# A change to a kernel

A Trainium2 kernel in Tile for eight cores. Each change is traced through the code before it is run; then its result is given, and at the end why.

## The inputs

From the reference program:

~~~python
D_MODEL = 1024
BATCH = 1
SEQ = 512
DEPTH = 1
MEM_LEN = 256
MOBA_HEADS = 8
MOBA_HEAD_DIM = 64
MOBA_BLOCK = 256
MOBA_TOPK = 3
FOX_HEADS = 8
FOX_HEAD_DIM = 64
MEM_HEADS = 4
MEM_HEAD_DIM = 128
Q_BLOCK = 128
ROPE_THETA = 500000.0
ROPE_FRACTION_DIV = 4
N_BRANCHES = 3
D_FF = ((-((-8 * D_MODEL) // 3)) + 255) // 256 * 256
NORM_EPS = 1e-6
MOBA_WIDTH = MOBA_HEADS * MOBA_HEAD_DIM
FOX_WIDTH = FOX_HEADS * FOX_HEAD_DIM
MEM_WIDTH = MEM_HEADS * MEM_HEAD_DIM
IN_SIZES = (MOBA_WIDTH,) * 3 + (FOX_WIDTH,) * 3 + (FOX_HEADS, MEM_WIDTH) + (D_MODEL,) * N_BRANCHES
D_IN = sum(IN_SIZES)
kernel_name = "hybrid_moba_fox_memory_layer"
_drawn_inputs = setup_float32
def setup_float32(seed: int = 0) -> dict:
    key = jax.random.key(0)
    ks = jax.random.split(key, 24)
    L = DEPTH
    def normal(k, shape, scale):
        return jax.random.normal(k, shape, jnp.float32) * scale
    def gain(k, shape):
        return 1.0 + 0.1 * jax.random.normal(k, shape, jnp.float32)
    return {
        "x": normal(ks[0], (BATCH, SEQ, D_MODEL), 1.0),
        "mem": normal(ks[1], (BATCH, MEM_LEN, D_MODEL), 1.0),
        "g_mix": gain(ks[2], (L, D_MODEL)),
        "w_in": normal(ks[3], (L, D_MODEL, D_IN), D_MODEL ** -0.5),
        "b_forget": 4.0 + 0.5 * jax.random.normal(ks[4], (L, FOX_HEADS), jnp.float32),
        "g_q_moba": gain(ks[5], (L, MOBA_HEAD_DIM)),
        "g_k_moba": gain(ks[6], (L, MOBA_HEAD_DIM)),
        "g_q_fox": gain(ks[7], (L, FOX_HEAD_DIM)),
        "g_k_fox": gain(ks[8], (L, FOX_HEAD_DIM)),
        "g_q_mem": gain(ks[9], (L, MEM_HEAD_DIM)),
        "g_k_mem": gain(ks[10], (L, MEM_HEAD_DIM)),
        "g_mem": gain(ks[11], (L, D_MODEL)),
        "w_mem_kv": normal(ks[12], (L, D_MODEL, 2 * MEM_WIDTH), D_MODEL ** -0.5),
        "w_br_moba": normal(ks[13], (L, MOBA_WIDTH, D_MODEL), MOBA_WIDTH ** -0.5),
        "w_br_fox": normal(ks[14], (L, FOX_WIDTH, D_MODEL), FOX_WIDTH ** -0.5),
        "w_br_mem": normal(ks[15], (L, MEM_WIDTH, D_MODEL), MEM_WIDTH ** -0.5),
        "w_out": normal(ks[16], (L, D_MODEL, D_MODEL), D_MODEL ** -0.5),
        "g_ffn": gain(ks[17], (L, D_MODEL)),
        "w_gate": normal(ks[18], (L, D_MODEL, D_FF), D_MODEL ** -0.5),
        "w_up": normal(ks[19], (L, D_MODEL, D_FF), D_MODEL ** -0.5),
        "w_down": normal(ks[20], (L, D_FF, D_MODEL), D_FF ** -0.5),
    }
def setup_float32(seed=0):
    import zlib
    import numpy as np
    out = dict(_drawn_inputs(seed))
    spreads = {}
    factors = {'g_q_moba': 5.983,
     'g_k_moba': 5.891,
     'g_q_fox': 4.584,
     'g_k_fox': 4.977,
     'g_q_mem': 8.0,
     'g_k_mem': 8.0,
     'g_mem': 6.234}
    for name, (base, spread) in spreads.items():
        noise = np.random.default_rng([zlib.crc32(name.encode()), seed]).standard_normal(out[name].shape)
        drawn = base * np.exp(spread * noise) if base else spread * noise
        out[name] = jnp.asarray(drawn.astype(out[name].dtype))
    for name, factor in factors.items():
        out[name] = (out[name] * factor).astype(out[name].dtype)
    return out
def setup_inputs():
    return {k: jnp.asarray(v).astype(jnp.bfloat16) for k, v in setup_float32(0).items()}
~~~

## The kernel

This version passes the check below. Lines that stand in the diff are not repeated here, as marked.

~~~python
from contextlib import ExitStack
import ml_dtypes
import numpy as np
from concourse import mybir, bass
bf = mybir.dt.bfloat16
f32 = mybir.dt.float32
AF = mybir.ActivationFunctionType
OP = mybir.AluOpType
AX = mybir.AxisListType
G = [list(range(8))]
ALL = ("core_a", "core_b", "hbm")
EPS = 1e-6
def input_shard_spec():
    return {
        "w_br_moba": (None, None, ALL),
        "w_br_fox": (None, None, ALL),
        "w_br_mem": (None, None, ALL),
        "w_out": (None, None, ALL),
        "w_gate": (None, None, ALL),
        "w_up": (None, None, ALL),
# ... lines 21 to 26 stand in the diff
    out = outs[0]
    pid = nc.sync.partition_id()
    pidv = nc.vector.partition_id()
    S.preload_act_table_set("natural_log_exp_and_others")
    def after(a, *bs):
        for b in bs:
            tc.add_manual_dep(a.ins, b.ins.name, mybir.DependencyInfo(mybir.DependencyClass.NoSync, mybir.DependencyReason.DATA),
                              reason="engine order")
    ii = np.arange(128)
    cb = np.zeros((128, 5, 128), np.float32)
    cb[:, 0] = np.eye(128)
    cb[:, 1] = (ii[:, None] <= ii[None, :]) * -1.0
    cb[:, 2] = -1.0
    cb[:, 3] = (ii[None, :] > ii[:, None]) * -1e30
    cb[:, 4] = 2 * np.eye(128)
    inv = 1.0 / (500000.0 ** (np.arange(8) * 2.0 / 16))
    ang = (np.arange(512)[:, None] * inv[None, :])
    cf = np.zeros((128, 2, 4, 16), np.float32)
    for t in range(4):
        a = ang[t * 128:(t + 1) * 128]
        cf[:, 0, t] = np.concatenate([np.cos(a), np.cos(a)], 1)
        cf[:, 1, t] = np.concatenate([np.sin(a), -np.sin(a)], 1)
    cbd = nc.inline_tensor(cb.reshape(128, 640).astype(ml_dtypes.bfloat16))
    cfd = nc.inline_tensor(cf.reshape(128, 128))
    es = ExitStack()
    sb = es.enter_context(tc.sbuf_pool(name="sb", bufs=1))
    wk = es.enter_context(tc.sbuf_pool(name="wk", bufs=2))
    pbig = es.enter_context(tc.psum_pool(name="pbig", bufs=2))
    ptp = es.enter_context(tc.psum_pool(name="ptp", bufs=3))
    py = es.enter_context(tc.psum_pool(name="py", bufs=1))
    yall = [sb.tile([128, 8, 256], bf, name=f"yall{c}") for c in range(2)]
    ycall = sb.tile([128, 8, 256], bf, name="ycall")
    mall = [sb.tile([128, 8, 256], bf, name=f"ma{c}") for c in range(2)]
    x2all = [sb.tile([128, 8, 256], bf, name=f"xa{c}") for c in range(2)]
    drs = [sb.tile([128, 8, 128], bf, name=f"dr{rt}") for rt in range(4)]
    fas = [sb.tile([128, 8, 128], bf, name=f"fa{rt}") for rt in range(4)]
    every = [*yall, ycall, *mall, *x2all, *drs, *fas]
    cc = es.enter_context(tc.collective(replica_groups=G, shared_outs=[e[:] for e in every], sems=len(every)))
    left = list(cc.sems)
    def bcast(dst, src, pat, kind="repeat"):
        r = left.pop(0)
        inc = cc.remote_dma_broadcast_einops(dst, src, remote_sem=r, **{kind: pat})
        cc.wait_inc(r, inc, acquire=[dst])
    cbt = sb.tile([128, 5, 128], bf, name="cbt")
    S.dma_start(out=cbt[:].rearrange("p a b -> p (a b)"), in_=cbd[:, :])
# ... lines 72 to 92 stand in the diff
    S.dma_start(out=grope[:, 0, :], in_=ins["g_q_moba"][0:1, 0:16].to_broadcast([128, 16]))
    S.dma_start(out=grope[:, 1, :], in_=ins["g_k_moba"][0:1, 0:16].to_broadcast([128, 16]))
    grB = sb.tile([10, 128], bf, name="grB")
    P.dma_start(out=grB[0:1, 64:128], in_=ins["g_q_moba"][0:1, :])
    P.dma_start(out=grB[0:1, 0:64], in_=ins["g_q_fox"][0:1, :])
    P.dma_start(out=grB[1:2, 64:128], in_=ins["g_k_moba"][0:1, :])
    P.dma_start(out=grB[1:2, 0:64], in_=ins["g_k_fox"][0:1, :])
    P.dma_start(out=grB[2:10, :], in_=ins["g_ffn"][0].rearrange("(k p) -> k p", p=128))
    gmemb = sb.tile([128, 2, 128], bf, name="gmemb")
    P.dma_start(out=gmemb[:, 0, :], in_=ins["g_q_mem"][0:1, :].to_broadcast([128, 128]))
# ... lines 103 to 118 stand in the diff
                          in_=w[0, :, bass.ds(pid * 128 + 3592 + 1024 * b, 128)].rearrange("(k p) c -> p k c", p=128))
    wbr = sb.tile([128, 8, 128], bf, name="wbr")
    nc.sync.dma_start(out=wbr[64:128], in_=ins["w_br_moba"][0].rearrange("(r d) c -> d r c", d=64))
    nc.sync.dma_start(out=wbr[0:64], in_=ins["w_br_fox"][0].rearrange("(r d) c -> d r c", d=64))
    wbc = sb.tile([128, 4, 128], bf, name="wbc")
    nc.sync.dma_start(out=wbc[:], in_=ins["w_br_mem"][0].rearrange("(r d) c -> d r c", d=128))
    xo = sb.tile([128, 4, 128], bf, name="xo")
    nc.sync.dma_start(out=xo[:], in_=x[0, :, bass.ds(pid * 128, 128)].rearrange("(t p) c -> p t c", p=128))
    wo = sb.tile([128, 8, 128], bf, name="wo")
    nc.sync.dma_start(out=wo[:], in_=ins["w_out"][0].rearrange("(r d) c -> d r c", d=128))
    wgu = sb.tile([128, 2, 8, 352], bf, name="wgu")
    nc.sync.dma_start(out=wgu[:, 0], in_=ins["w_gate"][0].rearrange("(k p) c -> p k c", p=128))
    nc.sync.dma_start(out=wgu[:, 1], in_=ins["w_up"][0].rearrange("(k p) c -> p k c", p=128))
# ... lines 132 to 141 stand in the diff
    V.memset(sel[32:33, :], 1.0)
    cka = sb.tile([33, 512], bf, name="cka")
    V.memset(cka[:], 0.0)
    halfp = sb.tile([128, 1], f32, name="halfp")
    V.memset(halfp[:], -0.5)
    epst = sb.tile([128, 1], f32, name="epst")
# ... lines 148 to 169 stand in the diff
        for tab, k in ((ropeC, 0), (ropeS, 1)):
            P.tensor_tensor(tab[:, :, i, :], cft[:, k, :, :], grope[:, i, :].unsqueeze(1).to_broadcast([128, 4, 16]), OP.mult)
# ... lines 172 to 177 stand in the diff
    def stats(i, src):
        sq = wk.tile([128, 1024], bf, name="sqj")
        S.activation(sq[:], src, AF.Square, accum_out=stat[:, i, 0:1])
    def rstat(i, n):
# ... lines 182 to 402 stand in the diff
    rb = sb.tile([128, 4], bf, name="rb")
    V.tensor_copy(rb[:], stat[:, 0:4, 1])
    rbp = ptp.tile([128, 512], f32, name="rbp", tag="tp")
    for t in range(4):
# ... lines 407 to 414 stand in the diff
        for k in range(8):
# ... lines 416 to 425 stand in the diff
        zc = py.tile([128, 256], f32, name="zc", tag="y")
        for r in range(8):
            for h in range(2):
                T.matmul(z[:, h, 0:256], lhsT=wbr[h * 64:h * 64 + 64, r, :], rhs=yall[c][h * 64:h * 64 + 64, r, :],
                         start=(r == 0), stop=(r == 7))
        for r in range(4):
            T.matmul(zc[:], lhsT=wbc[:, r, :], rhs=ycall[:, 2 * r + c, :], start=(r == 0), stop=(r == 3))
        m = [wk.tile([128, 256], bf, name=f"m{b}") for b in range(3)]
        for b, zz in ((0, z[:, 1, 0:256]), (1, z[:, 0, 0:256]), (2, zc[:])):
            V.scalar_tensor_tensor(m[b][:], th[:, b, c * 256:c * 256 + 256], 1.0, zz, OP.add, OP.mult)
        V.tensor_tensor(m[0][:], m[0][:], m[1][:], OP.add)
# ... lines 437 to 442 stand in the diff
            T.matmul(xp[:, t * 128:t * 128 + 128], lhsT=xo[:, 2 * c + t, :], rhs=id2, start=(t == 0), stop=False)
        for r in range(8):
            T.matmul(xp[:], lhsT=wo[:, r, :], rhs=mall[c][:, r, :], start=False, stop=(r == 7))
# ... lines 446 to 493 stand in the diff
~~~

## The check

Each version is built for the chip and then run in the instruction-level simulator with its race detector on. The run must end, and the outputs must be finite and agree with the reference within bounds. A version can fail by a data race, a semaphore race, a deadlock, NaN or inf, wrong values, a read of memory that it has not written, or a refusal by the build. The simulator fills memory that was never written with NaN and refuses most reads of bytes that still belong to an earlier tile. Tile gives a tile its slot at its first write; tiles of one tag take their slots in the order in which the code first writes them, while other ready work may be reordered; a deadlock over slots is found when the kernel is built.

## Change 1, to the kernel above

~~~diff
--- before.py
+++ after.py
@@ -21,6 +21,9 @@
         "w_down": (None, ALL, None),
     }
 def kernel(tc, ins, outs):
+    with tc.manual_schedule():
+        _body(tc, ins, outs)
+def _body(tc, ins, outs):
     nc = tc.nc
     V, S, P, T = nc.vector, nc.scalar, nc.gpsimd, nc.tensor
     x, mem, w = ins["x"], ins["mem"], ins["w_in"]
@@ -72,21 +75,37 @@
     idb, tri, triones, msk, id2 = cbt[:, 0, :], cbt[:, 1, :], cbt[:, 1:3, :], cbt[:, 3, :], cbt[:, 4, :]
     m1 = cbt[:, 2, :]
     xs = [sb.tile([128, 1024], bf, name=f"xs{t}") for t in range(4)]
-    for t in (0, 1):
+    ms = [sb.tile([128, 1024], bf, name=f"ms{t}") for t in range(2)]
+    wq = sb.tile([128, 8, 386], bf, name="wq")
+    V.memset(wq[:, :, 385:386], 0.0)
+    wmk = sb.tile([128, 8, 128], bf, name="wmk")
+    wmv = sb.tile([128, 8, 128], bf, name="wmv")
+    wc = sb.tile([128, 8, 128], bf, name="wc")
+    h2 = pid // 2
+    def cols(src, o, n):
+        return src[0, :, bass.ds(o, n)].rearrange("(k p) c -> p k c", p=128)
+    def load_x(t):
         nc.sync.dma_start(out=xs[t][:], in_=x[0, 128 * t:128 * t + 128, :])
+    def load_m(t):
+        nc.sync.dma_start(out=ms[t][:], in_=mem[0, 128 * t:128 * t + 128, :])
+    load_x(0)
+    nc.sync.dma_start(out=wmk[:], in_=cols(ins["w_mem_kv"], h2 * 128, 128))
+    for b in range(2):
+        for j in range(3):
+            nc.sync.dma_start(out=wq[:, :, (1 - b) * 192 + j * 64:(1 - b) * 192 + j * 64 + 64],
+                              in_=cols(w, pid * 64 + (b * 3 + j) * 512, 64))
+        if b == 0:
+            nc.sync.dma_start(out=wq[:, :, 384:385], in_=cols(w, pid + 3072, 1))
+    load_x(1)
+    nc.sync.dma_start(out=wc[:], in_=cols(w, h2 * 128 + 3080, 128))
+    load_x(2)
+    load_m(0)
+    load_x(3)
+    load_m(1)
+    nc.sync.dma_start(out=wmv[:], in_=cols(ins["w_mem_kv"], h2 * 128 + 512, 128))
     grA = sb.tile([16, 128], bf, name="grA")
     S.dma_start(out=grA[0:8, :], in_=ins["g_mix"][0].rearrange("(k p) -> k p", p=128))
     S.dma_start(out=grA[8:16, :], in_=ins["g_mem"][0].rearrange("(k p) -> k p", p=128))
-    wq = sb.tile([128, 8, 386], bf, name="wq")
-    for b in range(2):
-        for j in range(3):
-            nc.sync.dma_start(
-                out=wq[:, :, (1 - b) * 192 + j * 64:(1 - b) * 192 + j * 64 + 64],
-                in_=w[0, :, bass.ds(pid * 64 + (b * 3 + j) * 512, 64)].rearrange("(k p) c -> p k c", p=128))
-        if b == 0:
-            nc.sync.dma_start(out=wq[:, :, 384:385], in_=w[0, :, bass.ds(pid + 3072, 1)].rearrange("(k p) c -> p k c", p=128))
-    for t in (2, 3):
-        nc.sync.dma_start(out=xs[t][:], in_=x[0, 128 * t:128 * t + 128, :])
     cft = sb.tile([128, 2, 4, 16], f32, name="cft")
     S.dma_start(out=cft[:].rearrange("p a b c -> p (a b c)"), in_=cfd[:, :])
     grope = sb.tile([128, 2, 16], bf, name="grope")
@@ -103,16 +122,6 @@
     P.dma_start(out=gmemb[:, 1, :], in_=ins["g_k_mem"][0:1, :].to_broadcast([128, 128]))
     bfo = sb.tile([128, 1], bf, name="bfo")
     nc.sync.dma_start(out=bfo[:], in_=ins["b_forget"][0:1, bass.ds(pid, 1)].to_broadcast([128, 1]))
-    h2 = pid // 2
-    wmk = sb.tile([128, 8, 128], bf, name="wmk")
-    wmv = sb.tile([128, 8, 128], bf, name="wmv")
-    wc = sb.tile([128, 8, 128], bf, name="wc")
-    ms = [sb.tile([128, 1024], bf, name=f"ms{t}") for t in range(2)]
-    nc.sync.dma_start(out=wmk[:], in_=ins["w_mem_kv"][0, :, bass.ds(h2 * 128, 128)].rearrange("(k p) c -> p k c", p=128))
-    nc.sync.dma_start(out=wc[:], in_=w[0, :, bass.ds(h2 * 128 + 3080, 128)].rearrange("(k p) c -> p k c", p=128))
-    for t in range(2):
-        nc.sync.dma_start(out=ms[t][:], in_=mem[0, 128 * t:128 * t + 128, :])
-    nc.sync.dma_start(out=wmv[:], in_=ins["w_mem_kv"][0, :, bass.ds(h2 * 128 + 512, 128)].rearrange("(k p) c -> p k c", p=128))
     wg = sb.tile([128, 8, 384], bf, name="wg")
     for b in range(3):
         nc.sync.dma_start(out=wg[:, :, b * 128:b * 128 + 128],
@@ -132,10 +141,10 @@
     wdn = sb.tile([128, 3, 1024], bf, name="wdn")
     nc.sync.dma_start(out=wdn[:, 0:2, :], in_=ins["w_down"][0, 0:256, :].rearrange("(k p) c -> p k c", p=128))
     nc.sync.dma_start(out=wdn[0:96, 2, :], in_=ins["w_down"][0, 256:352, :])
+    wz = sb.tile([128, 512], bf, name="wz")
+    V.memset(wz[:], 0.0)
     ones = sb.tile([128, 1], bf, name="ones")
     V.memset(ones[:], 1.0)
-    wz = sb.tile([128, 512], bf, name="wz")
-    V.memset(wz[:], 0.0)
     sel = sb.tile([33, 128], bf, name="sel")
     V.memset(sel[:], 0.0)
     V.memset(sel[0:1, :], 1.0)
@@ -148,22 +157,15 @@
     V.memset(epst[:], EPS)
     one1 = sb.tile([128, 1], f32, name="one1")
     V.memset(one1[:], 1.0)
-    dummy = pbig.tile([128, 2, 512], f32, name="big")
-    for i in range(16):
-        T.matmul(dummy[:, i % 2, :], lhsT=wz[:, 0:128], rhs=wz[:], start=True, stop=True)
+    def warm(n):
+        d = py.tile([128, 512], f32, name="dummy", tag="y")
+        for _ in range(n):
+            T.matmul(d[:], lhsT=wz[:, 0:128], rhs=wz[:], start=True, stop=True)
+    warm(9)
     gT = sb.tile([128, 26], f32, name="gT")
     gps = py.tile([128, 16], bf, name="gps", tag="y")
     T.transpose(gps[:], grA[:], idb[0:16, 0:16])
     V.tensor_copy(gT[:, 0:16], gps[:])
-    gps2 = py.tile([128, 10], bf, name="gps2", tag="y")
-    T.transpose(gps2[:], grB[:], idb[0:10, 0:10])
-    V.tensor_copy(gT[:, 16:26], gps2[:])
-    gqc = sb.tile([128, 1], f32, name="gqc")
-    V.tensor_scalar(gqc[:], gT[:, 16:17], 0.125, None, OP.mult)
-    V.memset(gqc[64:80, :], 0.125)
-    gkc = sb.tile([128, 1], f32, name="gkc")
-    V.tensor_copy(gkc[:], gT[:, 17:18])
-    V.memset(gkc[64:80, :], 1.0)
     ropeC = sb.tile([128, 4, 2, 16], f32, name="ropeC")
     ropeS = sb.tile([128, 4, 2, 16], f32, name="ropeS")
     for i in range(2):
@@ -172,6 +174,8 @@
     gqk = sb.tile([128, 128], f32, name="gqk")
     P.tensor_tensor(gqk[:], gmemb[:, 0, :], gmemb[:, 1, :], OP.mult)
     P.tensor_scalar(gqk[:], gqk[:], 128 ** -0.5, None, OP.mult)
+    gqc = sb.tile([128, 1], f32, name="gqc")
+    gkc = sb.tile([128, 1], f32, name="gkc")
     stat = sb.tile([128, 8, 3], f32, name="stat")
     xT = sb.tile([128, 4, 8, 128], bf, name="xT")
     mT = sb.tile([128, 2, 8, 128], bf, name="mT")
@@ -182,221 +186,314 @@
         V.tensor_scalar(stat[:, i:i + n, 2], stat[:, i:i + n, 0], EPS / 1024, EPS * EPS, OP.mult, OP.add)
         S.activation(stat[:, i:i + n, 1], stat[:, i:i + n, 0], AF.Ln, bias=epst[:], scale=1.0 / 1024)
         S.activation(stat[:, i:i + n, 1], stat[:, i:i + n, 1], AF.Exp, scale=-0.5)
-    def transp(dst, src):
+    def transp(dst, src, on_act):
         tp = ptp.tile([128, 8, 128], bf, name="tp")
         for k in range(8):
             T.transpose(tp[:, k, :], src[:, k * 128:k * 128 + 128], idb)
-        S.copy(dst[:, 0:4, :], tp[:, 0:4, :])
-        V.tensor_copy(dst[:, 4:8, :], tp[:, 4:8, :])
-    for t in (0, 1):
-        transp(xT[:, t], xs[t])
-        stats(t, xs[t][:])
-    rstat(0, 2)
-    gTb = sb.tile([128, 8], bf, name="gTb")
-    V.tensor_copy(gTb[:], gps[:, 0:8])
-    for o, n in ((192, 64), (256, 64), (320, 64), (384, 1), (0, 64), (64, 64), (128, 64)):
-        V.tensor_tensor(wq[:, :, o:o + n], wq[:, :, o:o + n], gTb[:].unsqueeze(2).to_broadcast([128, 8, n]), OP.mult)
+        if on_act:
+            S.copy(dst, tp[:])
+        else:
+            V.tensor_copy(dst, tp[:])
     qT = [sb.tile([128, 2, 128], bf, name=f"qT{t}") for t in range(2)]
     kT = sb.tile([128, 4, 128], bf, name="kT")
     vv = [sb.tile([128, 2, 64], bf, name=f"vv{t}") for t in range(4)]
     lfh = sb.tile([128, 4], bf, name="lfh")
     lfl = sb.tile([128, 4], bf, name="lfl")
-    def proj(p):
-        pj = pbig.tile([128, 2, 512], f32, name="big")
-        for i in range(2):
+    ymf = [sb.tile([128, 256], bf, name=f"ymf{c}") for c in range(2)]
+    def heads(pj, i):
+        return pj[:, i, 0:384].rearrange("p (b c) -> p b c", b=2)
+    class Pair:
+        def __init__(self, p):
+            self.p = p
+            self.pj = pbig.tile([128, 2, 512], f32, name="big")
+        def proj(self, i):
             for k in range(8):
-                T.matmul(pj[:, i, 0:385], lhsT=xT[:, 2 * p + i, k, :], rhs=wq[:, k, 0:385], start=(k == 0), stop=(k == 7))
-        sq = wk.tile([128, 8, 64], f32, name="sqq")
-        ss = wk.tile([128, 2, 4], f32, name="ss")
-        qk = wk.tile([128, 2, 2, 2, 64], bf, name="qk")
-        S.activation(sq[:].rearrange("p (t b s) d -> p t b (s d)", t=2, b=2),
-                     pj[:, :, 0:384].rearrange("p t (b c) -> p t b c", b=2)[:, :, :, 0:128], AF.Square)
-        V.tensor_reduce(ss[:].rearrange("p t a -> p (t a)"), sq[:], axis=AX.X, op=OP.add)
-        V.scalar_tensor_tensor(ss[:], ss[:], 1.0 / 64, stat[:, 2 * p:2 * p + 2, 2].unsqueeze(2).to_broadcast([128, 2, 4]),
-                               OP.mult, OP.add)
-        sc = wk.tile([128, 2, 4], f32, name="sc")
-        S.activation(sc[:], ss[:], AF.Ln)
-        S.activation(sc[:], sc[:], AF.Exp, scale=-0.5)
-        for i in range(2):
-            V.tensor_tensor(qk[:, i].rearrange("p s b d -> p b s d"),
-                            pj[:, i, 0:384].rearrange("p (b c) -> p b c", b=2)[:, :, 0:128].rearrange("p b (s d) -> p b s d", s=2),
-                            sc[:, i].rearrange("p (b s) -> p b s", b=2).unsqueeze(3).to_broadcast([128, 2, 2, 64]), OP.mult)
-        ra = wk.tile([128, 2, 2, 2, 16], f32, name="ra")
-        xr = qk[:, :, :, 1, 0:16]
-        V.tensor_tensor(ra[:, 0], xr, ropeC[:, 2 * p:2 * p + 2], OP.mult)
-        V.tensor_tensor(ra[:, 1], xr, ropeS[:, 2 * p:2 * p + 2], OP.mult)
-        V.tensor_tensor(qk[:, :, :, 1, 0:8], ra[:, 0, :, :, 0:8], ra[:, 1, :, :, 8:16], OP.add)
-        V.tensor_tensor(qk[:, :, :, 1, 8:16], ra[:, 0, :, :, 8:16], ra[:, 1, :, :, 0:8], OP.add)
-        tq = ptp.tile([128, 2, 2, 128], bf, name="tq", tag="tp")
-        for s in range(2):
+                T.matmul(self.pj[:, i, 0:385], lhsT=xT[:, 2 * self.p + i, k, :], rhs=wq[:, k, 0:385],
+                         start=(k == 0), stop=(k == 7))
+        def norm(self):
+            p, pj = self.p, self.pj
+            ps = slice(2 * p, 2 * p + 2)
+            sq = wk.tile([128, 8, 64], f32, name="sqq")
+            ss = wk.tile([128, 2, 4], f32, name="ss")
+            S.activation(sq[:].rearrange("p (t b s) d -> p t b (s d)", t=2, b=2),
+                         pj[:, :, 0:384].rearrange("p t (b c) -> p t b c", b=2)[:, :, :, 0:128], AF.Square)
+            V.tensor_reduce(ss[:].rearrange("p t a -> p (t a)"), sq[:], axis=AX.X, op=OP.add)
+            V.scalar_tensor_tensor(ss[:], ss[:], 1.0 / 64, stat[:, ps, 2].unsqueeze(2).to_broadcast([128, 2, 4]), OP.mult, OP.add)
+            self.sc = wk.tile([128, 2, 4], f32, name="sc")
+            S.activation(self.sc[:], ss[:], AF.Ln)
+            S.activation(self.sc[:], self.sc[:], AF.Exp, scale=-0.5)
+            self.z = wk.tile([128, 2], f32, name="z")
+            self.fa = wk.tile([128, 2], f32, name="fa")
+            V.tensor_tensor(self.z[:], pj[:, :, 384], stat[:, ps, 1], OP.mult)
+            V.tensor_tensor(self.z[:], self.z[:], bfo[:].to_broadcast([128, 2]), OP.add)
+            V.scalar_tensor_tensor(self.fa[:], self.z[:], -1.0, self.z[:], OP.mult, OP.min)
+        def scale(self):
+            p, pj, sc = self.p, self.pj, self.sc
+            self.qk = qk = wk.tile([128, 2, 2, 2, 64], bf, name="qk")
             for i in range(2):
-                T.transpose(tq[:, s, i, :], qk[:, i, s].rearrange("p b d -> p (b d)"), idb)
-        S.activation(qT[p][:], tq[:, 0], AF.Copy, scale=gqc[:])
-        V.tensor_scalar(kT[:, 2 * p:2 * p + 2, :], tq[:, 1], gkc[:], None, OP.mult)
-        z = wk.tile([128, 2], f32, name="z")
-        fa = wk.tile([128, 2], f32, name="fa")
-        V.tensor_tensor(z[:], pj[:, :, 384], stat[:, 2 * p:2 * p + 2, 1], OP.mult)
-        V.tensor_tensor(z[:], z[:], bfo[:].to_broadcast([128, 2]), OP.add)
-        V.scalar_tensor_tensor(fa[:], z[:], -1.0, z[:], OP.mult, OP.min)
-        S.activation(fa[:], fa[:], AF.Exp)
-        S.activation(fa[:], fa[:], AF.Ln, bias=one1[:])
-        V.scalar_tensor_tensor(fa[:], z[:], 0.0, fa[:], OP.min, OP.subtract)
-        V.tensor_copy(lfh[:, 2 * p:2 * p + 2], fa[:])
-        V.tensor_tensor(lfl[:, 2 * p:2 * p + 2], fa[:], lfh[:, 2 * p:2 * p + 2], OP.subtract)
-        for i in range(2):
-            S.activation(vv[2 * p + i][:], pj[:, i, 0:384].rearrange("p (b c) -> p b c", b=2)[:, :, 128:192], AF.Copy,
-                         scale=stat[:, 2 * p + i, 1:2])
-        ck = py.tile([33, 2, 128], f32, name="ck", tag="y")
-        steps = [(t_, m1, 2) for t_ in range(2 * p)] + [(2 * p, None, 2), (2 * p + 1, tri, 1)]
-        n = 0
-        for t_, rhs, wd in steps:
-            for l in (lfh, lfl):
-                lhs = l[:, t_:t_ + 1].to_broadcast([128, 33])
-                if rhs is None:
-                    T.matmul(ck[:], lhsT=lhs, rhs=triones, start=(n == 0), stop=False)
-                elif wd == 2:
-                    T.matmul(ck[:], lhsT=lhs, rhs=rhs.unsqueeze(1).to_broadcast([128, 2, 128]), start=(n == 0), stop=False)
+                V.tensor_tensor(qk[:, i].rearrange("p s b d -> p b s d"),
+                                heads(pj, i)[:, :, 0:128].rearrange("p b (s d) -> p b s d", s=2),
+                                sc[:, i].rearrange("p (b s) -> p b s", b=2).unsqueeze(3).to_broadcast([128, 2, 2, 64]), OP.mult)
+            ra = wk.tile([128, 2, 2, 2, 16], f32, name="ra")
+            xr = qk[:, :, :, 1, 0:16]
+            V.tensor_tensor(ra[:, 0], xr, ropeC[:, 2 * p:2 * p + 2], OP.mult)
+            V.tensor_tensor(ra[:, 1], xr, ropeS[:, 2 * p:2 * p + 2], OP.mult)
+            V.tensor_tensor(qk[:, :, :, 1, 0:8], ra[:, 0, :, :, 0:8], ra[:, 1, :, :, 8:16], OP.add)
+            V.tensor_tensor(qk[:, :, :, 1, 8:16], ra[:, 0, :, :, 8:16], ra[:, 1, :, :, 0:8], OP.add)
+            S.activation(self.fa[:], self.fa[:], AF.Exp)
+            S.activation(self.fa[:], self.fa[:], AF.Ln, bias=one1[:])
+            for i in range(2):
+                S.activation(vv[2 * p + i][:], heads(pj, i)[:, :, 128:192], AF.Copy, scale=stat[:, 2 * p + i, 1:2])
+        def turn(self):
+            p, qk, fa, z = self.p, self.qk, self.fa, self.z
+            tk = ptp.tile([128, 2, 128], bf, name="tk", tag="tp")
+            tq = ptp.tile([128, 2, 128], bf, name="tq", tag="tp")
+            for s, d in ((1, tk), (0, tq)):
+                for i in range(2):
+                    T.transpose(d[:, i, :], qk[:, i, s].rearrange("p b d -> p (b d)"), idb)
+            V.scalar_tensor_tensor(fa[:], z[:], 0.0, fa[:], OP.min, OP.subtract)
+            V.tensor_copy(lfh[:, 2 * p:2 * p + 2], fa[:])
+            V.tensor_tensor(lfl[:, 2 * p:2 * p + 2], fa[:], lfh[:, 2 * p:2 * p + 2], OP.subtract)
+            V.tensor_scalar(kT[:, 2 * p:2 * p + 2, :], tk[:], gkc[:], None, OP.mult)
+            S.activation(qT[p][:], tq[:], AF.Copy, scale=gqc[:])
+        def cums(self):
+            p = self.p
+            ck = py.tile([33, 2, 128], f32, name="ck", tag="y")
+            n = 0
+            for t_ in range(2 * p + 2):
+                for l in (lfh, lfl):
+                    lhs = l[:, t_:t_ + 1].to_broadcast([128, 33])
+                    if t_ < 2 * p:
+                        T.matmul(ck[:], lhsT=lhs, rhs=m1.unsqueeze(1).to_broadcast([128, 2, 128]), start=(n == 0), stop=False)
+                    elif t_ == 2 * p:
+                        T.matmul(ck[:], lhsT=lhs, rhs=triones, start=(n == 0), stop=False)
+                    else:
+                        T.matmul(ck[:, 1, :], lhsT=lhs, rhs=tri, start=False, stop=(l is lfl))
+                    n += 1
+            c0 = slice(256 * p, 256 * p + 256)
+            ckf = ck[:].rearrange("p a b -> p (a b)")
+            tb = wk.tile([33, 256], bf, name="tb")
+            S.copy(tb[32:33], ckf[32:33])
+            S.copy(cka[0:1, c0], ckf[0:1])
+            V.tensor_tensor(cka[32:33, c0], ckf[32:33], tb[32:33], OP.subtract)
+    class Attn:
+        def __init__(self, t):
+            self.t, self.n = t, 128 * (t + 1)
+        def scores(self):
+            t, n = self.t, self.n
+            self.s = s = pbig.tile([128, 2, 512], f32, name="big")
+            for h in range(2):
+                T.matmul(s[:, h, 0:n], lhsT=qT[t // 2][h * 64:h * 64 + 64, t % 2, :],
+                         rhs=kT[h * 64:h * 64 + 64, 0:t + 1, :].rearrange("p a b -> p (a b)"), start=True, stop=False)
+            for h in range(2):
+                T.matmul(s[:, h, n - 128:n], lhsT=idb, rhs=msk, start=False, stop=(h == 1))
+            T.matmul(s[:, 0, 0:n], lhsT=sel[:], rhs=cka[:, 0:n], start=False, stop=True)
+        def soft(self):
+            n, s = self.n, self.s
+            nm = wk.tile([128, 2], f32, name="nm")
+            V.tensor_reduce(nm[:], s[:, :, 0:n], axis=AX.X, op=OP.max, negate=True)
+            rs = wk.tile([128, 2], f32, name="rs")
+            self.pr = wk.tile([128, 2, 512], bf, name="pr")
+            for h in range(2):
+                S.activation(self.pr[:, h, 0:n], s[:, h, 0:n], AF.Exp, bias=nm[:, h:h + 1], accum_out=rs[:, h:h + 1])
+            self.rs = rs
+        def diag(self):
+            ri = wk.tile([128, 2], f32, name="ri")
+            V.reciprocal(ri[:], self.rs[:])
+            self.dg = wk.tile([128, 2, 128], bf, name="dg")
+            for h in range(2):
+                V.tensor_scalar(self.dg[:, h, :], idb, ri[:, h:h + 1], None, OP.mult)
+        def turn(self):
+            t = self.t
+            self.pts = [wk.tile([128, 4, 128], bf, name=f"pts{h}") for h in range(2)]
+            for h in range(2):
+                pt = ptp.tile([128, 4, 128], f32, name="pt", tag="tp")
+                for j in range(t + 1):
+                    T.matmul(pt[:, j, :], lhsT=self.pr[:, h, j * 128:j * 128 + 128], rhs=self.dg[:, h, :], start=True, stop=True)
+                if h == 0:
+                    S.copy(self.pts[h][:, 0:t + 1, :], pt[:, 0:t + 1, :])
                 else:
-                    T.matmul(ck[:, 1, :], lhsT=lhs, rhs=rhs, start=False, stop=(l is lfl))
-                n += 1
-        c0 = slice(256 * p, 256 * p + 256)
-        ckf = ck[:].rearrange("p a b -> p (a b)")
-        tb = wk.tile([33, 256], bf, name="tb")
-        S.copy(cka[0:1, c0], ckf[0:1])
-        S.copy(tb[32:33], ckf[32:33])
-        V.tensor_tensor(cka[32:33, c0], ckf[32:33], tb[32:33], OP.subtract)
-    proj(0)
-    for t in (2, 3):
-        transp(xT[:, t], xs[t])
-        stats(t, xs[t][:])
-    rstat(2, 2)
-    proj(1)
-    ymf = [sb.tile([128, 256], bf, name=f"ymf{c}") for c in range(2)]
-    last_exp = []
-    def attn(t):
-        n = 128 * (t + 1)
-        s = pbig.tile([128, 2, 512], f32, name="big")
-        for h in range(2):
-            T.matmul(s[:, h, 0:n], lhsT=qT[t // 2][h * 64:h * 64 + 64, t % 2, :],
-                     rhs=kT[h * 64:h * 64 + 64, 0:t + 1, :].rearrange("p a b -> p (a b)"), start=True, stop=False)
-        T.matmul(s[:, 0, 0:n], lhsT=sel[:], rhs=cka[:, 0:n], start=False, stop=False)
-        for h in range(2):
-            T.matmul(s[:, h, n - 128:n], lhsT=idb, rhs=msk, start=False, stop=True)
-        nm = wk.tile([128, 2], f32, name="nm")
-        V.tensor_reduce(nm[:], s[:, :, 0:n], axis=AX.X, op=OP.max, negate=True)
-        rs = wk.tile([128, 2], f32, name="rs")
-        pr = wk.tile([128, 2, 512], bf, name="pr")
-        for h in range(2):
-            last_exp.append(S.activation(pr[:, h, 0:n], s[:, h, 0:n], AF.Exp, bias=nm[:, h:h + 1], accum_out=rs[:, h:h + 1]))
-        ri = wk.tile([128, 2], f32, name="ri")
-        V.reciprocal(ri[:], rs[:])
-        dg = wk.tile([128, 2, 128], bf, name="dg")
-        for h in range(2):
-            V.tensor_scalar(dg[:, h, :], idb, ri[:, h:h + 1], None, OP.mult)
-        y = py.tile([128, 128], f32, name="y")
-        for h in range(2):
-            pt = ptp.tile([128, 4, 128], f32, name="pt", tag="tp")
-            for j in range(t + 1):
-                T.matmul(pt[:, j, :], lhsT=pr[:, h, j * 128:j * 128 + 128], rhs=dg[:, h, :], start=True, stop=True)
-            pts = wk.tile([128, 4, 128], bf, name=f"pts{h}")
-            if h == 0:
-                S.copy(pts[:, 0:t + 1, :], pt[:, 0:t + 1, :])
-            else:
-                V.tensor_copy(pts[:, 0:t + 1, :], pt[:, 0:t + 1, :])
-            for j in range(t + 1):
-                T.matmul(y[h * 64:h * 64 + 64, :], lhsT=vv[j][:, h, :], rhs=pts[:, j, :], start=(j == 0), stop=(j == t))
-        V.tensor_copy(ymf[t // 2][:, (t % 2) * 128:(t % 2) * 128 + 128], y[:])
+                    V.tensor_copy(self.pts[h][:, 0:t + 1, :], pt[:, 0:t + 1, :])
+        def pv(self):
+            t = self.t
+            y = py.tile([128, 128], f32, name="y")
+            for h in range(2):
+                for j in range(t + 1):
+                    T.matmul(y[h * 64:h * 64 + 64, :], lhsT=vv[j][:, h, :], rhs=self.pts[h][:, j, :], start=(j == 0), stop=(j == t))
+            V.tensor_copy(ymf[t // 2][:, (t % 2) * 128:(t % 2) * 128 + 128], y[:])
     wkl = sb.tile([128, 8, 128], bf, name="wkl")
     wcl = sb.tile([128, 8, 128], bf, name="wcl")
     wkh = sb.tile([128, 8, 128], bf, name="wkh")
     wch = sb.tile([128, 8, 128], bf, name="wch")
     xhT = sb.tile([128, 2, 8, 128], bf, name="xhT")
     ftmp = sb.tile([128, 8, 128], f32, name="ftmp")
-    for src, go, hi, lo in ((wmk, 8, wkh, wkl), (wc, 0, wch, wcl)):
-        P.tensor_tensor(ftmp[:], src[:], gT[:, go:go + 8].unsqueeze(2).to_broadcast([128, 8, 128]), OP.mult)
-        for k in range(8):
-            V.tensor_scalar(hi[:, k, :], src[:, k, :], gT[:, go + k:go + k + 1], None, OP.mult)
+    def fold(src, go, hi, lo):
+        gb = gT[:, go:go + 8].unsqueeze(2).to_broadcast([128, 8, 128])
+        if lo is None:
+            P.tensor_tensor(hi[:], src[:], gb, OP.mult)
+            return
+        P.tensor_tensor(ftmp[:], src[:], gb, OP.mult)
+        P.tensor_copy(hi[:], ftmp[:])
         P.tensor_tensor(lo[:], ftmp[:], hi[:], OP.subtract)
     hv = pidv % 2
     mv = sb.tile([128, 2, 128], bf, name="mv")
-    qkc = sb.tile([128, 2, 4, 128], bf, name="qkc")
-    def memproj():
-        V.tensor_copy(xhT[:], xT[:, bass.ds(hv * 2, 2)])
-        V.tensor_copy(stat[:, 6:8, :], stat[:, bass.ds(hv * 2, 2), :])
-        for t in range(2):
-            transp(mT[:, t], ms[t])
-            stats(4 + t, ms[t][:])
-        rstat(4, 2)
-        for k in range(8):
-            V.tensor_scalar(wmv[:, k, :], wmv[:, k, :], gT[:, 8 + k:9 + k], None, OP.mult)
-        pj = pbig.tile([128, 2, 4, 128], f32, name="bigm", tag="big")
-        for i in (2, 3, 0, 1):
+    qkh = sb.tile([128, 4, 128], bf, name="qkh")
+    qkl = sb.tile([128, 4, 128], bf, name="qkl")
+    kqh = sb.tile([128, 4, 128], bf, name="kqh")
+    kql = sb.tile([128, 4, 128], bf, name="kql")
+    yc = sb.tile([128, 256], bf, name="yc")
+    class Mem:
+        def start(self):
+            self.pj = pbig.tile([128, 2, 4, 128], f32, name="bigm", tag="big")
+        def proj(self, i):
             src, hi, lo = (xhT[:, i - 2], wch, wcl) if i > 1 else (mT[:, i], wkh, wkl)
             for k in range(8):
-                T.matmul(pj[:, 0, i, :], lhsT=src[:, k, :], rhs=hi[:, k, :], start=(k == 0), stop=False)
-                T.matmul(pj[:, 0, i, :], lhsT=src[:, k, :], rhs=lo[:, k, :], start=False, stop=(k == 7))
-        for i in range(2):
+                T.matmul(self.pj[:, 0, i, :], lhsT=src[:, k, :], rhs=hi[:, k, :], start=(k == 0), stop=False)
+                T.matmul(self.pj[:, 0, i, :], lhsT=src[:, k, :], rhs=lo[:, k, :], start=False, stop=(k == 7))
+        def projv(self, i):
             for k in range(8):
-                T.matmul(pj[:, 1, i, :], lhsT=mT[:, i, k, :], rhs=wmv[:, k, :], start=(k == 0), stop=(k == 7))
-        sq = wk.tile([128, 4, 128], f32, name="sqm")
-        S.activation(sq[:], pj[:, 0], AF.Square)
-        ss = wk.tile([128, 4], f32, name="ssm")
-        V.tensor_reduce(ss[:], sq[:], axis=AX.X, op=OP.add)
-        V.scalar_tensor_tensor(ss[:], ss[:], 1.0 / 128, stat[:, 4:8, 2], OP.mult, OP.add)
-        sc = wk.tile([128, 4], f32, name="scm")
-        S.activation(sc[:], ss[:], AF.Ln)
-        S.activation(sc[:], sc[:], AF.Exp, scale=-0.5)
-        qf = wk.tile([128, 4, 128], f32, name="qf")
-        for i in range(2):
-            V.scalar_tensor_tensor(qf[:, i], pj[:, 0, i], sc[:, i:i + 1], gqk[:], OP.mult, OP.mult)
-        V.tensor_tensor(qf[:, 2:4], pj[:, 0, 2:4], sc[:, 2:4].unsqueeze(2).to_broadcast([128, 2, 128]), OP.mult)
-        for i in range(2):
-            S.activation(mv[:, i], pj[:, 1, i], AF.Copy, scale=stat[:, 4 + i, 1:2])
-        S.copy(qkc[:, 0], qf[:])
-        V.tensor_tensor(qkc[:, 1], qf[:], qkc[:, 0], OP.subtract)
-    yc = sb.tile([128, 256], bf, name="yc")
-    def memattn():
-        tk = ptp.tile([128, 2, 4, 128], bf, name="tk", tag="tp")
-        for l in range(2):
-            for i in range(4):
-                T.transpose(tk[:, l, i, :], qkc[:, l, i, :], idb)
-        kq = sb.tile([128, 2, 4, 128], bf, name="kq")
-        S.copy(kq[:, 0], tk[:, 0])
-        V.tensor_copy(kq[:, 1], tk[:, 1])
-        s = pbig.tile([128, 2, 512], f32, name="big")
-        for t in range(2):
-            for n, (a, b) in enumerate(((0, 0), (1, 0), (0, 1))):
-                T.matmul(s[:, t, 0:256], lhsT=kq[:, a, 2 + t, :], rhs=kq[:, b, 0:2, :].rearrange("p a b -> p (a b)"),
-                         start=(n == 0), stop=(n == 2))
-        nm = wk.tile([128, 2], f32, name="nm")
-        V.tensor_reduce(nm[:], s[:, :, 0:256], axis=AX.X, op=OP.max, negate=True)
-        pr = wk.tile([128, 2, 256], bf, name="prm")
-        rs = wk.tile([128, 2], f32, name="rs")
-        for t in range(2):
-            last_exp.append(S.activation(pr[:, t], s[:, t, 0:256], AF.Exp, bias=nm[:, t:t + 1], accum_out=rs[:, t:t + 1]))
-        ri = wk.tile([128, 2], f32, name="ri")
-        V.reciprocal(ri[:], rs[:])
-        dg = wk.tile([128, 2, 128], bf, name="dg")
-        for t in range(2):
-            V.tensor_scalar(dg[:, t, :], idb, ri[:, t:t + 1], None, OP.mult)
-        pt = ptp.tile([128, 2, 256], f32, name="ptm", tag="tp")
-        for t in range(2):
+                T.matmul(self.pj[:, 1, i, :], lhsT=mT[:, i, k, :], rhs=wmv[:, k, :], start=(k == 0), stop=(k == 7))
+        def norm(self):
+            pj = self.pj
+            sq = wk.tile([128, 4, 128], f32, name="sqm")
+            S.activation(sq[:], pj[:, 0], AF.Square)
+            ss = wk.tile([128, 4], f32, name="ssm")
+            V.tensor_reduce(ss[:], sq[:], axis=AX.X, op=OP.add)
+            V.scalar_tensor_tensor(ss[:], ss[:], 1.0 / 128, stat[:, 4:8, 2], OP.mult, OP.add)
+            sc = wk.tile([128, 4], f32, name="scm")
+            S.activation(sc[:], ss[:], AF.Ln)
+            S.activation(sc[:], sc[:], AF.Exp, scale=-0.5)
+            self.sc = sc
+        def split(self):
+            pj, sc = self.pj, self.sc
+            qf = wk.tile([128, 4, 128], f32, name="qf")
+            for i in range(2):
+                V.scalar_tensor_tensor(qf[:, i], pj[:, 0, i], sc[:, i:i + 1], gqk[:], OP.mult, OP.mult)
+            V.tensor_tensor(qf[:, 2:4], pj[:, 0, 2:4], sc[:, 2:4].unsqueeze(2).to_broadcast([128, 2, 128]), OP.mult)
+            S.copy(qkh[:], qf[:])
+            V.tensor_tensor(qkl[:], qf[:], qkh[:], OP.subtract)
+            for i in range(2):
+                S.activation(mv[:, i], pj[:, 1, i], AF.Copy, scale=stat[:, 4 + i, 1:2])
+        def turn(self):
+            th_ = ptp.tile([128, 4, 128], bf, name="th_", tag="tp")
+            tl_ = ptp.tile([128, 4, 128], bf, name="tl_", tag="tp")
+            for d, s_ in ((th_, qkh), (tl_, qkl)):
+                for i in range(4):
+                    T.transpose(d[:, i, :], s_[:, i, :], idb)
+            S.copy(kqh[:], th_[:])
+            V.tensor_copy(kql[:], tl_[:])
+        def scores(self):
+            self.s = s = pbig.tile([128, 2, 512], f32, name="big")
+            for t in range(2):
+                for n, (a, b) in enumerate(((kqh, kqh), (kqh, kql), (kql, kqh))):
+                    T.matmul(s[:, t, 0:256], lhsT=a[:, 2 + t, :], rhs=b[:, 0:2, :].rearrange("p a b -> p (a b)"),
+                             start=(n == 0), stop=(n == 2))
+        def soft(self):
+            s = self.s
+            nm = wk.tile([128, 2], f32, name="nm")
+            V.tensor_reduce(nm[:], s[:, :, 0:256], axis=AX.X, op=OP.max, negate=True)
+            self.pr = wk.tile([128, 2, 256], bf, name="prm")
+            self.rs = rs = wk.tile([128, 2], f32, name="rs")
+            for t in range(2):
+                S.activation(self.pr[:, t], s[:, t, 0:256], AF.Exp, bias=nm[:, t:t + 1], accum_out=rs[:, t:t + 1])
+        def out(self):
+            ri = wk.tile([128, 2], f32, name="ri")
+            V.reciprocal(ri[:], self.rs[:])
+            dg = wk.tile([128, 2, 128], bf, name="dg")
+            for t in range(2):
+                V.tensor_scalar(dg[:, t, :], idb, ri[:, t:t + 1], None, OP.mult)
+            pt = ptp.tile([128, 2, 256], f32, name="ptm", tag="tp")
+            for t in range(2):
+                for j in range(2):
+                    T.matmul(pt[:, j, t * 128:t * 128 + 128], lhsT=self.pr[:, t, j * 128:j * 128 + 128], rhs=dg[:, t, :],
+                             start=True, stop=True)
+            pts = wk.tile([128, 2, 256], bf, name="ptsm")
+            V.tensor_copy(pts[:], pt[:])
+            y = py.tile([128, 256], f32, name="ym", tag="y")
             for j in range(2):
-                T.matmul(pt[:, j, t * 128:t * 128 + 128], lhsT=pr[:, t, j * 128:j * 128 + 128], rhs=dg[:, t, :], start=True, stop=True)
-        pts = wk.tile([128, 2, 256], bf, name="ptsm")
-        V.tensor_copy(pts[:], pt[:])
-        y = py.tile([128, 256], f32, name="ym", tag="y")
-        for j in range(2):
-            T.matmul(y[:], lhsT=mv[:, j], rhs=pts[:, j, :], start=(j == 0), stop=(j == 1))
-        V.tensor_copy(yc[:], y[:])
-    attn(0)
-    attn(1)
+                T.matmul(y[:], lhsT=mv[:, j], rhs=pts[:, j, :], start=(j == 0), stop=(j == 1))
+            V.tensor_copy(yc[:], y[:])
+    fold(wmk, 8, wkh, wkl)
+    transp(xT[:, 0], xs[0], True)
+    stats(0, xs[0][:])
+    warm(14)
+    gps2 = py.tile([128, 10], bf, name="gps2", tag="y")
+    T.transpose(gps2[:], grB[:], idb[0:10, 0:10])
+    V.tensor_copy(gT[:, 16:26], gps2[:])
+    V.tensor_scalar(gqc[:], gT[:, 16:17], 0.125, None, OP.mult)
+    V.memset(gqc[64:80, :], 0.125)
+    V.tensor_copy(gkc[:], gT[:, 17:18])
+    V.memset(gkc[64:80, :], 1.0)
+    for k in range(8):
+        V.tensor_scalar(wq[:, k, :], wq[:, k, :], gT[:, k:k + 1], None, OP.mult)
+    fold(wc, 0, wch, wcl)
+    pa = Pair(0)
+    pa.proj(0)
+    transp(xT[:, 1], xs[1], True)
+    stats(1, xs[1][:])
+    pa.proj(1)
+    rstat(0, 2)
+    transp(xT[:, 2], xs[2], False)
+    transp(mT[:, 0], ms[0], False)
+    pa.norm()
+    stats(2, xs[2][:])
+    pb = Pair(1)
+    pb.proj(0)
+    pa.scale()
+    transp(xT[:, 3], xs[3], True)
+    stats(3, xs[3][:])
+    pa.turn()
+    pb.proj(1)
+    rstat(2, 2)
+    pa.cums()
+    V.tensor_copy(xhT[:], xT[:, bass.ds(hv * 2, 2)])
+    V.tensor_copy(stat[:, 6:8, :], stat[:, bass.ds(hv * 2, 2), :])
+    transp(mT[:, 1], ms[1], False)
+    pb.norm()
+    a0, a1, a2, a3 = [Attn(t) for t in range(4)]
+    a0.scores()
+    a0.soft()
+    pb.scale()
+    fold(wmv, 8, wmv, None)
+    stats(4, ms[0][:])
+    stats(5, ms[1][:])
+    a1.scores()
+    a0.diag()
+    a1.soft()
+    pb.turn()
+    rstat(4, 2)
+    a0.turn()
+    a1.diag()
+    pb.cums()
+    a0.pv()
+    a1.turn()
+    m = Mem()
+    m.start()
+    m.proj(0)
+    m.proj(1)
+    a2.scores()
+    a2.soft()
+    a1.pv()
     bcast(yall[0][:], ymf[0][:], "R p f -> S p R f")
-    memproj()
-    attn(2)
-    attn(3)
+    m.proj(2)
+    m.proj(3)
+    m.projv(0)
+    m.projv(1)
+    a2.diag()
+    m.norm()
+    a2.turn()
+    a3.scores()
+    m.split()
+    a3.soft()
+    a2.pv()
+    m.turn()
+    a3.diag()
+    a3.turn()
+    m.scores()
+    m.soft()
+    a3.pv()
     bcast(yall[1][:], ymf[1][:], "R p f -> S p R f")
-    memattn()
+    m.out()
     bcast(ycall[:], yc[:], "R p f -> S p R f")
     for k in range(8):
         V.tensor_scalar(wg[:, k, :], wg[:, k, :], gT[:, k:k + 1], None, OP.mult)
@@ -407,8 +504,7 @@
         T.matmul(rbp[:, t * 128:t * 128 + 128], lhsT=rb[:, t:t + 1].to_broadcast([128, 128]), rhs=idb, start=True, stop=True)
     rbc = sb.tile([128, 512], f32, name="rbc")
     V.tensor_copy(rbc[:], rbp[:])
-    pre = S.preload_act_table_set("silu_and_others")
-    after(pre, *last_exp)
+    S.preload_act_table_set("silu_and_others")
     th = sb.tile([128, 3, 512], bf, name="th")
     for b in range(3):
         ga = ptp.tile([128, 512], f32, name="ga", tag="tp")
@@ -416,10 +512,7 @@
             T.matmul(ga[:], lhsT=wg[:, k, b * 128:b * 128 + 128], rhs=xT[:, :, k, :], start=(k == 0), stop=(k == 7))
         gs = wk.tile([128, 512], bf, name="gs")
         V.tensor_tensor(gs[:], ga[:], rbc[:], OP.mult)
-        after(S.activation(th[:, b, :], gs[:], AF.Tanh, scale=0.5), pre)
-    for i in range(2):
-        for k in range(8):
-            V.tensor_scalar(wgu[:, i, k, :], wgu[:, i, k, :], gT[:, 18 + k:19 + k], None, OP.mult)
+        S.activation(th[:, b, :], gs[:], AF.Tanh, scale=0.5)
     x2o = [sb.tile([128, 256], bf, name=f"x2o{c}") for c in range(2)]
     for c in range(2):
         z = pbig.tile([128, 2, 512], f32, name="big")
@@ -437,6 +530,9 @@
         mg = wk.tile([128, 256], bf, name="mg")
         V.tensor_tensor(mg[:], m[0][:], m[2][:], OP.add)
         bcast(mall[c][:], mg[:], "R p f -> S p R f")
+    for i in range(2):
+        for k in range(8):
+            V.tensor_scalar(wgu[:, i, k, :], wgu[:, i, k, :], gT[:, 18 + k:19 + k], None, OP.mult)
     for c in range(2):
         xp = ptp.tile([128, 256], f32, name="xp", tag="tp")
         for t in range(2):
@@ -446,48 +542,65 @@
         S.activation(x2o[c][:], xp[:], AF.Copy, scale=0.5)
         bcast(x2all[c][:], x2o[c][:], "R p f -> S p R f")
     FF = ((0, 128), (128, 128), (256, 96))
-    for rt in range(4):
-        c, t = rt // 2, rt % 2
-        xa = x2all[c]
-        rsl = slice(t * 128, t * 128 + 128)
+    rsl = [slice((rt % 2) * 128, (rt % 2) * 128 + 128) for rt in range(4)]
+    st = [dict() for _ in range(4)]
+    r2 = sb.tile([128, 4], f32, name="r2")
+    def up(rt):
+        xa = x2all[rt // 2]
         sq = wk.tile([128, 8, 128], bf, name="sq2")
-        V.tensor_tensor(sq[:], xa[:, :, rsl], xa[:, :, rsl], OP.mult)
+        V.tensor_tensor(sq[:], xa[:, :, rsl[rt]], xa[:, :, rsl[rt]], OP.mult)
         gu = pbig.tile([128, 2, 512], f32, name="big")
         for i in range(2):
             for k in range(8):
-                T.matmul(gu[:, i, 0:352], lhsT=xa[:, k, rsl], rhs=wgu[:, i, k, :], start=(k == 0), stop=(k == 7))
-        ssp = ptp.tile([128, 1], f32, name="ssp", tag="tp")
-        for k in range(8):
-            T.matmul(ssp[:], lhsT=sq[:, k, :], rhs=ones[:], start=(k == 0), stop=(k == 7))
-        r2 = wk.tile([128, 1], f32, name="r2")
-        V.tensor_scalar(r2[:], ssp[:], 1.0 / 1024, EPS, OP.mult, OP.add)
-        P.tensor_tensor(r2[:], r2[:], halfp[:], OP.pow)
+                T.matmul(gu[:, i, 0:352], lhsT=xa[:, k, rsl[rt]], rhs=wgu[:, i, k, :], start=(k == 0), stop=(k == 7))
+            if i == 0:
+                ssp = py.tile([128, 1], f32, name="ssp", tag="y")
+                for k in range(8):
+                    T.matmul(ssp[:], lhsT=sq[:, k, :], rhs=ones[:], start=(k == 0), stop=(k == 7))
+                V.tensor_scalar(r2[:, rt:rt + 1], ssp[:], 1.0 / 1024, EPS, OP.mult, OP.add)
+                P.tensor_tensor(r2[:, rt:rt + 1], r2[:, rt:rt + 1], halfp[:], OP.pow)
         sg = wk.tile([128, 352], bf, name="sg")
-        after(S.activation(sg[:], gu[:, 0, 0:352], AF.Silu, scale=r2[:]), pre)
-        act = wk.tile([128, 352], bf, name="act")
-        V.scalar_tensor_tensor(act[:], gu[:, 1, 0:352], r2[:], sg[:], OP.mult, OP.mult)
+        S.activation(sg[:], gu[:, 0, 0:352], AF.Silu, scale=r2[:, rt:rt + 1])
+        st[rt]["act"] = act = wk.tile([128, 352], bf, name="act")
+        V.scalar_tensor_tensor(act[:], gu[:, 1, 0:352], r2[:, rt:rt + 1], sg[:], OP.mult, OP.mult)
+    def down(rt):
+        act = st[rt]["act"]
         ta = ptp.tile([128, 3, 128], bf, name="ta", tag="tp")
         for i, (o, n) in enumerate(FF):
             T.transpose(ta[0:n, i, :], act[:, o:o + n], idb)
         aT = wk.tile([128, 3, 128], bf, name="aT")
-        V.tensor_copy(aT[:, 0:2, :], ta[:, 0:2, :])
+        S.copy(aT[:, 0:2, :], ta[:, 0:2, :])
         S.copy(aT[0:96, 2, :], ta[0:96, 2, :])
-        dn = pbig.tile([128, 2, 512], f32, name="big")
         for hh in range(2):
+            dn = ptp.tile([128, 512], f32, name="dn", tag="tp")
             for i, (o, n) in enumerate(FF):
-                T.matmul(dn[:, hh, :], lhsT=aT[0:n, i, :], rhs=wdn[0:n, i, hh * 512:hh * 512 + 512], start=(i == 0), stop=(i == 2))
-        db = wk.tile([128, 8, 128], bf, name="db")
-        S.copy(db[:, 0:4, :].rearrange("p a b -> p (a b)"), dn[:, 0, :])
-        V.tensor_copy(db[:, 4:8, :].rearrange("p a b -> p (a b)"), dn[:, 1, :])
-        dr = drs[rt]
-        bcast(dr[:], db[:], "R p S f -> S p R f", "rearrange")
+                T.matmul(dn[:], lhsT=aT[0:n, i, :], rhs=wdn[0:n, i, hh * 512:hh * 512 + 512], start=(i == 0), stop=(i == 2))
+            if hh == 0:
+                db = wk.tile([128, 8, 128], bf, name="db")
+                S.copy(db[:, 0:4, :].rearrange("p a b -> p (a b)"), dn[:])
+            else:
+                V.tensor_copy(db[:, 4:8, :].rearrange("p a b -> p (a b)"), dn[:])
+        bcast(drs[rt][:], db[:], "R p S f -> S p R f", "rearrange")
+    def fin(rt):
         fo = py.tile([128, 128], f32, name="fo", tag="y")
-        T.matmul(fo[:], lhsT=x2o[c][:, rsl], rhs=idb, start=True, stop=False)
+        T.matmul(fo[:], lhsT=x2o[rt // 2][:, rsl[rt]], rhs=idb, start=True, stop=False)
         for r in range(8):
-            T.matmul(fo[:], lhsT=idb, rhs=dr[:, r, :], start=False, stop=(r == 7))
+            T.matmul(fo[:], lhsT=idb, rhs=drs[rt][:, r, :], start=False, stop=(r == 7))
         fs = wk.tile([128, 128], bf, name="fs")
         V.tensor_copy(fs[:], fo[:])
-        fa_ = fas[rt]
-        bcast(fa_[:], fs[:], "R p f -> S p R f")
-        nc.sync.dma_start(out=out[0, rt * 128:rt * 128 + 128, :], in_=fa_[:].rearrange("p a b -> p (a b)"))
+        bcast(fas[rt][:], fs[:], "R p f -> S p R f")
+        nc.sync.dma_start(out=out[0, rt * 128:rt * 128 + 128, :], in_=fas[rt][:].rearrange("p a b -> p (a b)"))
+    warm(6)
+    up(0)
+    up(1)
+    down(0)
+    up(2)
+    down(1)
+    fin(0)
+    up(3)
+    down(2)
+    fin(1)
+    down(3)
+    fin(2)
+    fin(3)
     es.close()
~~~

### Trace

1. Hunks in order.
   - The body moves into `_body` under `tc.manual_schedule()`.
   - Input loads are reordered on the sync queue; `wq` column 385 gets a memset.
   - `wz` and `ones` swap, and the dummy matmuls become `warm(n)` in tag `y`.
   - `gps2`, `gqc` and `gkc` move, and `gTb` goes.
   - `proj`, `attn`, `memproj` and `memattn` become staged classes called interleaved; `qkc` and `kq` are split in two.
   - The folds of `wmk` and `wc`, high parts included, and of `wmv` go to GpSimd.
   - The `after` edges go, and the `wgu` scaling moves behind the `mall` broadcasts.
   - The FFN loop becomes `up`/`down`/`fin`; `ssp` moves to tag `y`, `dn` to tag `tp`, and `r2` to `sb`.

2. Are the moved loads complete? `wq` receives (1-b)*192 + j*64. For b=0 the offsets are 192, 256, 320 plus column 384; for b=1 they are 0, 64, 128. Columns 0 to 384 are covered. The new scaling reads `wq[:, k, :]`, all 386 columns, so 385 would be NaN without `V.memset(wq[:, :, 385:386], 0.0)`, which stands ahead. `h2 = pid // 2` precedes its uses. Offsets of `wmk`, `wmv` and `wc` (0, 512, 3080) are unchanged, and all six `xs`/`ms` tiles are loaded.

3. PSUM space: `pbig` is 2 slots of 4 KiB, four banks; `ptp` is three; `py` is one. `dummy` is 512 f32, exactly 2 KiB; `dn` likewise. Eight banks hold. SBUF: the split tiles have the same bytes, `r2` is tiny and `gTb` is gone, so growth is negligible.

4. Is a `pbig` slot wanted while both holders still have later uses in issue order? First writes run pa, pb, a0, a1, m, a2, a3, m.s, then `z` twice and `gu` four times.
   - pa's last read is the `vv` activation in `pa.scale()`, before `a0.scores()`.
   - pb's is in `pb.scale()`, before `a1.scores()`.
   - `m.proj(0)` comes after `a0.soft()` and `a1.soft()`; `a2.scores()` finds the other slot free.
   - At `a3.scores()` m still holds its slot, since `m.split()` reads `pj` later. a2's slot was finished by `a2.soft()`.

   Tile allocates from a free pool, so a3 takes a2's slot.

5. Suppose instead that a3 had to follow m in strict turn. The PE would stall at `a3.scores()` until `m.split()`, which runs on Vector and Scalar. Those instructions need `sc`, `pj`, `gqk` and `stat`, none from a3, and they precede `a3.soft()` on both queues. The engines would still progress, leaving only builder behaviour as a residue. `m.scores()` follows `m.split()`, so that slot is free by then.

6. Tag `tp`, three slots: every holder is filled and evacuated inside one method. `tk`/`tq`, `th_`/`tl_` and the two `pt` tiles need two at a time. In `down`, `ta` is read into `aT` before `dn`, and each `dn` is copied in its own trip. No holder survives across calls.

7. Tag `y`, one slot: `dummy` has no reader, and its accessors are PE matmuls issued before `gps`. `gps` formerly lived on for `gTb`; now its only read is the copy into `gT[:, 0:16]`, ahead of `warm(14)`. `ck`, `y`, `ym`, `zc`, `ssp` and `fo` are each copied out before the next write in issue order. `up(3)` writes `ssp` after `fin(0)` copied `fo`.

8. `wk` with two buffers:
   - `pr`: a0 and a1 are live together; `a2.soft()` follows `a0.turn()` and `a1.turn()`; `a3.soft()` follows `a2.turn()`.
   - `rs` is consumed in each `diag` before two newer ones exist; Mem's follows `a3.diag()`.
   - `pts`: a1's pair survives until `a1.pv()`, before `a2.turn()`.
   - `act`: `up(0)`, `up(1)`, `down(0)`, `up(2)`, `down(1)`, `up(3)` gives at most two live.
   - `qk`, `sc`, `z` and `fa` have exactly two instances.

   No tile waits on a later instruction.

9. Does every staged read follow its producer?
   - `pa.norm()` reads `stat[:, 0:2, 1]` and `2`; `rstat(0, 2)` precedes.
   - `pb.norm()` follows `rstat(2, 2)`, itself after `stats(2)` and `stats(3)`.
   - The copy into `stat[:, 6:8, :]` follows both; `rstat(4, 2)` precedes `m.norm()`, so `stat[:, 4:8, 2]` is full.
   - `xhT` is copied after `transp(xT[:, 3], ...)`.
   - `gqc` and `gkc` are written before `pa.turn()`.
   - `a2.scores()` needs `kT` block 2, `qT[1]` and `cka` columns 256 to 383, from `pb.turn()` and `pb.cums()`, both earlier.
   - `a0.scores()` and `a1.scores()` use only pair 0.

10. Do the accumulation groups survive reordering? In `scores`, banks h=0 and h=1 are separate. Each starts once, takes the mask, and bank 0 takes `sel` last with `stop=True`. The Trainium skill's PSUM page says a `first_mm` clears bits for the whole bank and keeps the data. So `m.proj(1)` starting in the bank of `m.proj(0)` damages nothing: group 0 has ended and is only read later. In `up`, `ssp` sits between the two `gu` groups, in another bank. `ck` for p=1 runs m1 twice, `triones`, then `tri`, each for `lfh` and `lfl`, starting at n=0.

11. Can the GpSimd folds go wrong? Operands are all SBUF. `hi` is the bf16 rounding of `ftmp`, and `lo = ftmp - hi` remains the exact residue. Consecutive Pool instructions touch the same partitions on the same core, so the GPSIMD page's cross-core hazard does not arise, and Tile tracks these reads. `fold(wmv, 8, wmv, None)` is an aligned in-place multiply, ahead of `m.projv(0)`. `gT[:, 8:16]` is written before the first fold. `wq` is now scaled by f32 `gT`, at least as exact as `gTb`.

12. Activation tables: the `after` edges are replaced by issue order. The last Exp is in `m.soft()`, before `S.preload_act_table_set("silu_and_others")`; Tanh and Silu follow. Later Scalar work is copies. Under the ScalarE page, a function missing from the active set gives silent garbage, but no Exp or Ln is issued after the switch.

13. Broadcasts: 2 yall + 1 ycall + 2 mall + 2 x2all + 4 drs + 4 fas = 15, equal to `len(every)`. Every core pops in the same order, each sem used once. Each send depends only on earlier local work and earlier broadcasts, so no cycle between cores appears. `fin(0)` reads `drs[0]` after `down(0)`; the output DMA reads `fas[rt]` after its acquire.

14. The FFN: `r2[:, rt:rt + 1]` is written by Vector, raised by GpSimd, then read as scale. The column is fixed per rt. `wgu` is scaled before `up(0)`. `aT[0:96, 2, :]` meets `wdn[0:96, 2, ...]` with n=96. Both halves of `db` are filled before the send. Vector takes only one PSUM tensor in each changed instruction, for instance `gu[:, 1]` with SBUF `sg`.

15. Weighing: no certain fault appears. The riskiest access is the `a3.scores()` write while `bigm` is live; the read of `a2.s` in `a2.soft()` closes it by freeing the other slot. What remains is the builder's handling of slots under the fixed order. The forecast is a pass, with a slot deadlock as the leading alternative.

Verdict before the run: it passes the check (chance of passing: 77 in 100).

### Result

The version passed the check.

## Why change 1 passed

A near version read memory that it had not written, or went out of bounds:

~~~text
concourse.bass_interp.WorkerFailure: Worker process crashed during simulation: 1 (exit code 1), 2 (exit code 1), 3 (exit code 1), 4 (exit code 1), 5 (exit code 1), 6 (exit code 1), 7 (exit code 1), 8 (exit code 1)
Worker 1 raised RuntimeError: Attempt to read data for sbuf tensor wq_144 (id: 28) accessed memory that's partially uninitialized
(The other workers' errors are in this exception's `raised`, and on stderr.)
~~~

From that version to this one:

~~~diff
--- before.py
+++ after.py
@@ -78,4 +78,5 @@
     ms = [sb.tile([128, 1024], bf, name=f"ms{t}") for t in range(2)]
     wq = sb.tile([128, 8, 386], bf, name="wq")
+    V.memset(wq[:, :, 385:386], 0.0)
     wmk = sb.tile([128, 8, 128], bf, name="wmk")
     wmv = sb.tile([128, 8, 128], bf, name="wmv")
~~~

The place where it could most easily have broken is the scaling of `wq`, declared `[128, 8, 386]`. The sync DMAs fill it by ranges: for b=0, 64 columns each at 192, 256 and 320, plus `wq[:, :, 384:385]`; for b=1, 64 each at 0, 64 and 128. Together they write columns 0 to 384, and no DMA writes column 385.

The passing kernel scaled seven slices, `for o, n in ((192, 64), ... (384, 1), ...)`, which never touch 385. The change replaces them with `V.tensor_scalar(wq[:, k, :], wq[:, k, :], gT[:, k:k + 1], None, OP.mult)`, which reads all 386 columns. The projection still reads only `wq[:, k, 0:385]`, so column 385 never reaches a result.

The line that keeps it right is `V.memset(wq[:, :, 385:386], 0.0)`, issued ahead of the scaling on the same Vector queue and tracked by Tile. The near version differs by that line alone, and its run stopped with `sbuf tensor wq_144` and "partially uninitialized". The message names the tensor, not the reader; the reader is the full-width `tensor_scalar`, since it is the only read of `wq` in the code that includes column 385. The deciding rule, no read of memory never written, comes from the check. The chip's behaviour is not run.

The trace in hindsight. The forecast was right. Step 2 decided it: it counted columns 0 to 384, saw the scaling take all 386 and closed column 385 with the memset. Its "would be NaN" is not what the near run reported: the read itself was refused as "partially uninitialized".
Step 7 is false in "PE matmuls issued before `gps`": that holds for `warm(9)`; `warm(14)` and `warm(6)` are issued after it.
Step 6 is false in saying that the two `pt` tiles "need two at a time": `Attn.turn()` copies each `pt` out in its own trip, before the next is written.
The broadcast count of 15 and the slot sequences recount correctly. Steps 5 and 15 left slot handling under the fixed order open; the pass settles it for this build.

To carry over. When per-slice operations on a tile are widened to one operation over the whole tile, compare the tile's declared width with the columns that its loads write, and check that any padding column is written before the wider read.
